# A change to a kernel

A Trainium2 kernel in Tile. Each change is traced through the code before it is run; then its result is given, and at the end why.

## The inputs

From the reference program:

~~~python
D_MODEL = 1024
BATCH = 1
SEQ = 256
DEPTH = 2
GRID_W = 64
ROPE_THETA = 500000.0
Q_BLOCK = 128
A_HEADS = 4
A_HEAD_DIM = 64
A_ROT = A_HEAD_DIM // 4
A_Q = A_HEADS * 2 * A_HEAD_DIM
A_K = A_HEADS * 2 * A_HEAD_DIM
A_V = A_HEADS * 2 * A_HEAD_DIM
B_HEADS = 8
B_NOPE = 64
B_ROPE = 32
B_V = 64
B_Q_RANK = 256
B_KV_RANK = 128
C_HEADS = 16
C_HEAD_DIM = 64
C_WIDTH = C_HEADS * C_HEAD_DIM
NA_ROWS = 8
NA_COLS = 16
N_GROUPS = 4
EXPERTS_PER_GROUP = 8
N_EXPERTS = N_GROUPS * EXPERTS_PER_GROUP
TOP_K = 2
D_EXPERT = 512
MOE_BLOCK = 128
DN_ALPHA = (2 * DEPTH) ** 0.25
DN_BETA = (8 * DEPTH) ** -0.25
LN_EPS = 1e-5
RMS_EPS = 1e-6
EVEN_IN = A_Q + A_K + A_V + B_Q_RANK + B_KV_RANK + B_ROPE
EVEN_SPLITS = (A_Q, A_Q + A_K, A_Q + A_K + A_V, A_Q + A_K + A_V + B_Q_RANK,
               A_Q + A_K + A_V + B_Q_RANK + B_KV_RANK)
EVEN_OUT = A_HEADS * 2 * A_HEAD_DIM + B_HEADS * B_V
N_EVEN = (DEPTH + 1) // 2
N_ODD = DEPTH // 2
DEPTH_2 = 1
D_MIX = D_MODEL
D_LRU = D_MIX // 2
def setup_inputs(seed=0):
    out = dict(first_inputs(seed))
    for name, value in second_inputs(seed + 1).items():
        if name != "x":
            out[name + "_2"] = value
    return out
def setup_inputs(seed=0):
    import zlib
    import numpy as np
    out = dict(_drawn_inputs(seed))
    spreads = {}
    factors = {'even_lam_k2': 3.211,
     'even_subln_g': 5.215,
     'even_q_norm_g': 8.0,
     'even_kv_norm_g': 8.0,
     'odd_rel_bias': 23.407,
     'b_router_group': 4.393,
     'b_router_expert': 6.351,
     'lru_gate_a_b_2': 31.081,
     'lru_gate_x_b_2': 8.0,
     'ret_norm_gain_2': 3.044,
     'ffn_conv_b_2': 4.514,
     'lru_norm_gain_2': 2.892,
     'norm2_gain_2': 3.235}
    for name, (base, spread) in spreads.items():
        noise = np.random.default_rng([zlib.crc32(name.encode()), seed]).standard_normal(out[name].shape)
        drawn = base * np.exp(spread * noise) if base else spread * noise
        out[name] = __import__('jax').numpy.asarray(drawn.astype(out[name].dtype))
    for name, factor in factors.items():
        out[name] = (out[name] * factor).astype(out[name].dtype)
    return out
~~~

## The kernel

This version passes the check below. Parts that the changes do not touch are left out, as marked.

~~~python
import math
from contextlib import ExitStack
import numpy as np
import concourse.bass as bass
import concourse.tile as tile
from concourse import mybir
from concourse.bass import ds
from concourse._compat import with_exitstack
F32 = mybir.dt.float32
F32R = mybir.dt.float32r
BF = mybir.dt.bfloat16
I32 = mybir.dt.int32
# ... lines 13 to 37 left out
for _n, _w in (("cw", 16), ("cb", 4), ("ba", 4), ("bx", 4), ("lam", 4), ("lg", 4), ("rg", 4),
# ... lines 39 to 43 left out
ROWS = ["ln1_g0", "ln1_b0", "ln2_g0", "ln2_b0", "ln1_g1", "ln1_b1", "ln2_g1", "ln2_b1", "n1", "n2", "fin"]
@with_exitstack
def two_blocks(ctx, tc, I, out, dbg=None):
    nc = tc.nc
    PSUM = bass.MemoryType.PSUM
    ctx.enter_context(tc.manual_schedule())
    keep = ctx.enter_context(tc.tile_pool(name="keep", bufs=1))
    ringp = ctx.enter_context(tc.tile_pool(name="ring", bufs=NSLOT))
    tiny = ctx.enter_context(tc.tile_pool(name="tiny", bufs=2))
    ca = keep.tile([128, CA_W], F32, name="ca")
    rows = keep.tile([128, 256], F32, name="rows")
    res = keep.tile([128, 2, 1024], F32, name="res")
    ttp = ctx.enter_context(tc.tile_pool(name="tt", bufs=1))
    def fresh():
        nonlocal thi, tlo
        t = ttp.tile([128, 4096], F32R, tag="tt", name="tokT")
# ... lines 60 to 71 left out
    def flat(n, i=None):
        a = I[n] if i is None else I[n][i]
        w = a.shape[1]
# ... lines 75 to 83 left out
    def expert_chunks(l):
        wg, wu, wd = I["w_gate"], I["w_up"], I["w_down"]
        for e in range(NE):
            for s in range(2):
                g = wg[l, e].rearrange("(p k) f -> p k f", k=8)[:, 4 * s:4 * s + 4, :]
                u = wu[l, e].rearrange("(p k) f -> p k f", k=8)[:, 4 * s:4 * s + 4, :]
                ix["gu", l, e, s] = add_chunk((slice(0, 2048), "p (k f) -> p k f", g),
# ... lines 91 to 110 left out
    for i in range(6):
        ix["up", 2 * i] = flat("up", 2 * i)
        ix["down", i] = flat("down", i)
        ix["up", 2 * i + 1] = flat("up", 2 * i + 1)
    ring = {}
    state = {"next": 0, "hold": 0, "tt": None, "last": 0}
    def issue(into=None):
# ... lines 118 to 122 left out
        for sl, pat, src in chunks[k]:
            d = t[:, sl]
            if pat:
                d = d.rearrange(pat, f=src.shape[2])
            nc.sync.dma_start(d, src)
        ring[k] = t
    def borrow(last):
        state["tt"], state["last"] = state["next"], last
        issue(ttp.tile([128, 4096], F32, tag="tt", name="ttr"))
# ... lines 132 to 151 left out
    def view(t, o, shape):
        n = 1
        for s in shape:
            n *= s
        a = t[:, o:o + n]
        if len(shape) == 2:
            a = a.rearrange("p (a b) -> p a b", b=shape[1])
        elif len(shape) == 3:
            a = a.rearrange("p (a b c) -> p a b c", b=shape[1], c=shape[2])
        return a
    def dump(name, ap):
        if dbg is not None and name in dbg:
# ... lines 164 to 168 left out
    def split(hi, lo, src):
        nc.scalar.activation(hi, src, AF.Copy)
        nc.vector.tensor_tensor(lo, src, hi.bitcast(F32), op=OP.subtract)
    def rstd_of(pool, ss, n, mean, eps, post=1.0, name="rstd"):
        v = pool.tile([128, n], F32, name=name + "v")
        nc.vector.tensor_scalar(v, ss, mean / post ** 2, eps / post ** 2, op0=OP.mult, op1=OP.add)
        r = pool.tile([128, n], F32, name=name)
        h = nhalf[:, :n] if n <= 4 else nhalf[:, 0:1].to_broadcast([128, n])
        nc.gpsimd.tensor_tensor(r, v, h, op=OP.pow)
        return r
    def cut(a, h):
        if isinstance(a, list):
            return a[h].rearrange("p (k q) -> p k q", q=128)
        if len(a.shape) == 3:
            return a[:, 4 * h:4 * h + 4, :]
        return a[:, h * 512:(h + 1) * 512].rearrange("p (k q) -> p k q", q=128)
    def nat(a, h):
# ... lines 186 to 195 stand in the diff
                                 start=True, stop=True)
            nc.scalar.activation(cut(dst, h), p.rearrange("p a (k q) -> p (a k) q", q=128), AF.Copy)
    def keep_warm(o, n, t):
        for _ in range(n):
            nc.tensor.matmul(o, ident, t, start=True, stop=True)
# ... lines 201 to 218 stand in the diff
            split(thi[:, g * 4:g * 4 + 4, c * 128:(c + 1) * 128],
                  tlo[:, g * 4:g * 4 + 4, c * 128:(c + 1) * 128], p)
            if g == 0 and between:
                r = between()
        return r
    class Pieces:
        def __init__(self, pool, order, nb, first=(), ahead=None):
            self.pool, self.ready, self.todo, self.nb = pool, [], list(order), nb
            self.n, self.first = 0, list(first)
            self.fill(ahead)
        def buf(self):
            if self.first:
                t = self.first.pop(0)
# ... lines 232 to 274 left out
    def form1(P, outs, W=None, lead=0, between=None):
        def mm(kt, c, w):
            s = slice(c * 128, c * 128 + 128)
            mm3(outs[c], thi[:, kt, s], tlo[:, kt, s], *w, kt == 0, kt == 7)
        ws = [P.next(False) for _ in range(lead)]
        for c in range(2):
            for kt in range(lead):
                mm(kt, c, ws[kt])
            if c == 0 and between:
                between()
        P.fill()
        for kt in range(8):
            if kt >= lead:
                w = P.next()
                for c in range(2):
                    mm(kt, c, w)
            if W:
                W.tick()
    def form2(P, o, W=None):
        for q in range(2):
            hi, lo = P.next()
# ... lines 296 to 301 left out
    def form_out(P, outs, rows, first, last, W=None):
        def mm(c, k, h, w):
            s = slice(c * 128, c * 128 + 128)
            mm3(outs[c][h], rows[k][0][:, s], rows[k][1][:, s], *w, first and k == 0, last and k == 3)
        order = [(k, h) for k in range(4) for h in range(2)]
        held = min(4, P.nb - 1) if last else 0
        for k, h in order[:8 - held]:
            w = P.next()
# ... lines 310 to 313 left out
        w = [P.next(False) for _ in range(held)]
# ... lines 315 to 319 left out
    def add_norm(outs, scale, us, g, b, junk, R):
# ... lines 321 to 325 left out
        def add(c):
            for h in range(2):
                r = res[:, c, h * 512:(h + 1) * 512]
                v.scalar_tensor_tensor(r, r, scale, outs[c][h], op0=OP.mult, op1=OP.add, accum_out=sums[:, c, h:h + 1])
        def centre(c):
            v.tensor_scalar(nmu[:, c:c + 1], sums[:, c, 0:1], sums[:, c, 1:2], -1.0 / 1024, op0=OP.add, op1=OP.mult)
            nc.scalar.activation(junk, res[:, c, :], AF.Square, bias=nmu[:, c:c + 1], accum_out=ss[:, c:c + 1])
            v.scalar_tensor_tensor(us[c], res[:, c, :], nmu[:, c:c + 1], g, op0=OP.add, op1=OP.mult)
            rs[c] = rstd_of(tiny, ss[:, c:c + 1], 1, 1.0 / 1024, LN_EPS, name=f"lnr{c}")
        def fin(c):
            v.scalar_tensor_tensor(res[:, c, :], us[c], rs[c], b, op0=OP.mult, op1=OP.add)
# ... lines 337 to 345 left out
        for _ in range(R.LEAD):
            next(t[0])
        for _ in t[0]:
            next(t[1])
        for _ in t[1]:
            pass
    def acc_norm(outs, us, g, b, junk, mid):
# ... lines 353 to 376 left out
        def fin(c):
            for h in range(2):
                v.scalar_tensor_tensor(cut(res[:, c, :], h), cut(us[c], h), R[c], cut(b, h), op0=OP.mult, op1=OP.add)
# ... lines 380 to 389 left out
    def rms_norm(c, g, u):
        ss = tiny.tile([128, 1], F32, name="rss")
        nc.scalar.activation(u[:, c, :], res[:, c, :], AF.Square, accum_out=ss)
# ... lines 393 to 395 left out
        for h in range(2):
            nc.vector.scalar_tensor_tensor(cut(u[:, c, :], h), cut(res[:, c, :], h), r, cut(g, h), op0=OP.mult, op1=OP.mult)
        yield
    RB = {}
    def router_bias(l, bank):
        wr = cav("wr").rearrange("p (l k f) -> p l k f", l=2, k=8)[:, l]
        p = bank([36], "rbp")
        for k in range(8):
            nc.tensor.matmul(p[0:36, 0:1], wr[:, k, :], cav("lb")[:, l * 8 + k:l * 8 + k + 1], start=k == 0, stop=k == 7)
        t = tiny.tile([36, 1], F32, name="rbc", bufs=1)
        nc.vector.tensor_copy(t, p[0:36, 0:1])
        yield
        p = bank([36], "rbp")
        nc.tensor.matmul(p, t.to_broadcast([36, 128]), ident[0:36, 0:36], start=True, stop=True)
        RB[l] = tiny.tile([128, 36], F32, name=f"rtb{l}", bufs=1)
        nc.vector.tensor_tensor(RB[l], p, cav("br").rearrange("p (l f) -> p l f", l=2)[:, l], op=OP.add)
        yield
    class Route:
# ... lines 414 to 421 left out
        def logits(self, c, u):
# ... lines 423 to 430 left out
            if c == 0:
                self.spare = self.bank([256], "wup")
            keep_warm(self.spare, 1, rows)
            for k in range(8):
                nc.tensor.matmul(o, x[k // 4][:, k % 4, :], self.wr[:, k, :], start=k == 0, stop=k == 7)
            if c:
                keep_warm(self.spare, 8, rows)
# ... lines 438 to 483 left out
                nc.scalar.activation(W[:, c], self.E[:, c], AF.Exp, bias=nm[:, c])
            for c in range(2):
                v.tensor_tensor_reduce(out=W[:, c], in0=W[:, c], in1=self.A[:, c], scale=1.0, scalar=0.0,
                                       op0=OP.mult, op1=OP.add, accum_out=den[:, c])
            v.tensor_tensor(den, den, sg, op=OP.mult)
            v.reciprocal(den, den)
            for c in range(2):
                v.tensor_scalar(W[:, c], W[:, c], den[:, c], None, op0=OP.mult)
            return W
    trib = keep.tile([128, 128], BF, name="trib")
    onesb = keep.tile([128, 1], BF, name="onesb")
    lneps = keep.tile([128, 1], F32, name="lneps")
    nc.vector.memset(lneps, LN_EPS)
# ... lines 497 to 505 stand in the diff
            for a, i in (("x", 0), ("w", 0), ("x", 1), ("w", 1), ("x", 2), ("x", 3), ("w", 2), ("w", 3)):
                if a == "x":
                    nc.sync.dma_start(xT[:, 2 * i:2 * i + 2, :], I["xT"][:, 2 * i:2 * i + 2, :])
                else:
                    nc.sync.dma_start(t[:, 832 * i:832 * i + 832], I["ev_in4"][:, 832 * i:832 * i + 832])
            ce = pool.tile([128, CE_W], F32, name="ce")
            def cev(n):
                o, w = CE[n]
                return ce[:, o:o + w]
            sa, sb, sc = scratch("sa"), scratch("sb"), scratch("sc")
            so = scratch("so", F32R)
            wb = piece_bufs(1, "wbe")
            issue()
# ... lines 519 to 523 left out
            nc.sync.dma_start(rows, I["rows"])
# ... lines 525 to 537 left out
            P = Pieces(wb + [pool.tile([128, 2, 512], F32R, name="wb4")], whole(ix["ev", 3], 416) + whole(ix["ev", 0]) + whole(ix["ev", 1]) + whole(ix["ev", 2])
                       + whole(ix["evo", 1]) + whole(ix["evo", 0]), 5, ahead=0)
            for i in range(4):
                split(thi[:, 2 * i:2 * i + 2], tlo[:, 2 * i:2 * i + 2], xT[:, 2 * i:2 * i + 2])
                P.fill(min(2 * i + 2, 4))
            for c in range(2):
                nc.sync.dma_start(res[:, c, :], I["x"][c * 128:(c + 1) * 128, :])
            W = Weave()
# ... lines 546 to 556 left out
            def rope(dst, src, tab, nh, half, c):
# ... lines 558 to 562 left out
                nc.vector.tensor_tensor(a, src, C, op=OP.mult)
                nc.vector.tensor_tensor(b, src, S, op=OP.mult)
                nc.vector.tensor_tensor(dst[:, :, 0:half], a[:, :, 0:half], b[:, :, half:], op=OP.add)
                nc.vector.tensor_tensor(dst[:, :, half:], a[:, :, half:], b[:, :, 0:half], op=OP.add)
            ta = cev("ropea").rearrange("p (c s d) -> p c s d", c=2, s=2)
            tb = cev("ropeb").rearrange("p (c s d) -> p c s d", c=2, s=2)
            def qk_evac(j, c, o):
                src = o.rearrange("p (h d) -> p h d", d=64)
                dst = qk_tok[:, j, c, :].rearrange("p (h d) -> p h d", d=64)
                nc.scalar.activation(dst[:, :, 16:], src[:, :, 16:], AF.Copy)
                rope(dst[:, :, 0:16], src[:, :, 0:16], ta, 8, 8, c)
# ... lines 574 to 765 left out
            gb = view(sa, 0, [2, 1024])
            put(37, load_row, "ln1_g0", gb[:, 0, :])
            put(37, load_row, "ln1_b0", gb[:, 1, :])
# ... lines 769 to 772 left out
            rb = router_bias(0, bank)
            for t in (38, 40):
                put(t, next, rb)
            o = [bank([416], "hl") for _ in range(2)]
            form1(P, o, W)
            l_norm(o)
            for j in range(2):
                o = [bank([512], "hq") for _ in range(2)]
                form1(P, o, W)
                for c in range(2):
                    qk_evac(j, c, o[c])
            o = [bank([512], "hv") for _ in range(2)]
            form1(P, o, W)
            nc.scalar.activation(v_d[:, 0, :], o[0], AF.Copy)
            nc.vector.tensor_copy(v_d[:, 1, :], o[1])
            mo = [[bank([512], "mo") for _ in range(2)] for _ in range(2)]
            form_out(P, mo, rows_of(lhi, llo, 0), True, False, W)
            W.flush()
            issue()
            nc.vector.tensor_copy(trib, cav("tri"))
            nc.vector.tensor_copy(onesb, cav("ones"))
            form_out(P, mo, rows_of(thi, tlo, 0), False, True)
            add_norm(mo, ALPHA, [sa[:, 1024 * c:1024 * c + 1024] for c in (2, 3)], gb[:, 0, :], gb[:, 1, :],
                     ce.bitcast(BF)[:, 0:1024], R)
            for _ in range(2):
                issue()
            borrow(ix["dn", 0, NE - 4])
            dump("x1_0", res)
            return R
    R = even()
    if dbg is not None and "x1_0" in dbg:
        return
# ... lines 805 to 824 stand in the diff
            cnt = pool.tile([128, 1], F32, name="cnt")
            cnti = pool.tile([128, 1], I32, name="cnti")
            posT = pool.tile([32, 256], BF, name="posT")
            identa = pool.tile([128, 128], F32, name="identa")
            selb = pool.tile([32, 32], BF, name="selb")
            def gates():
                W = G["w"] = R.gates()
                v.scalar_tensor_tensor(over, pos, float(CAP) + 0.5, W, op0=OP.is_gt, op1=OP.mult)
                v.tensor_copy(cnti, cnt)
# ... lines 834 to 844 stand in the diff
                t = G[g] = pool.tile([128, 2, 2, 64], F32, name="oneh")
                for c in range(2):
                    v.tensor_tensor(t[:, c], pos[:, c, 2 * g:2 * g + 2, None].to_broadcast([128, 2, 64]),
# ... lines 848 to 862 stand in the diff
                                         start=c == 0, stop=c == 1)
                    if k == 2:
                        yield
                d = xg[:, u * 4:(u + 1) * 4]
                if u:
                    nc.scalar.activation(d, p, AF.Copy)
                else:
# ... lines 870 to 881 stand in the diff
                    for k in range(4):
                        kt = half * 4 + k
                        for j in range(2):
                            nc.tensor.matmul(gu[j * 64:(j + 1) * 64], xg[:, kt, s], t[:, :, k, j * 256:(j + 1) * 256],
# ... lines 886 to 892 stand in the diff
                        scatter(e // 2 - 1, 0)
                h = pool.tile([128, 256], F32, name="h", bufs=1)
                nc.scalar.activation(h, gu[:, 0, :], AF.Silu)
# ... lines 896 to 902 stand in the diff
                t = pool.tile([128, 256], F32, name="pm")
                v.tensor_scalar(t, p, cav("slot"), WS.pop(g), op0=OP.is_equal, op1=OP.mult)
# ... lines 905 to 917 stand in the diff
                        nc.tensor.matmul(y[c * 64:(c + 1) * 64], hT[:, k % 2, (k // 2) * 64:(k // 2) * 64 + 64],
                                         t[:, k, c * 512:(c + 1) * 512], start=k == 0, stop=k == 3)
                done(ix["dn", l, e])
                for c in range(2):
                    d = ys[e % 2 * 64:e % 2 * 64 + 64, c, :]
                    if c == e % 2:
                        nc.scalar.activation(d, y[c * 64:(c + 1) * 64], AF.Copy)
                    else:
                        v.tensor_copy(d, y[c * 64:(c + 1) * 64])
            def scatter(g, m):
                for c in range(2):
                    nc.tensor.matmul(acc[m][c], PM[g][:, m * 128:(m + 1) * 128], ys[:, c, :], start=g == 0, stop=g == NE // 2 - 1)
            def overflow():
                f = ttp.tile([128, 4096], F32, tag="tt", name="ovf")
                ox = f[:, 0:1024].rearrange("p (k q) -> p k q", k=8)
                ow = f[:, 1024:1536]
# ... lines 934 to 941 stand in the diff
                    for c in range(2):
                        for g in range(2):
                            for k in range(4):
                                nc.tensor.transpose(p4[:, k, :], res[:, c, (g * 4 + k) * 128:(g * 4 + k + 1) * 128], ident)
                            v.tensor_copy(ox[:, g * 4:g * 4 + 4], p4)
                        with tc.For_i(0, NE, 1) as e:
                            wg = I["w_gate"][l][ds(e, 1)].rearrange("o (p k) f -> (o p) k f", k=8)
                            wu = I["w_up"][l][ds(e, 1)].rearrange("o (p k) f -> (o p) k f", k=8)
                            wd = I["w_down"][l][ds(e, 1)].rearrange("o (k p) f -> (o p) k f", p=128)
                            v.tensor_copy(oc, over[:, c, ds(e, 1)])
                            for fh in range(2):
                                fs = slice(fh * 256, fh * 256 + 256)
                                for k in range(8):
                                    nc.gpsimd.dma_start(ow[:, 0:256], wg[:, k, fs])
                                    nc.gpsimd.dma_start(ow[:, 256:512], wu[:, k, fs])
                                    nc.tensor.matmul(gu, ox[:, k, :], ow,
                                                     start=k == 0, stop=k == 7)
                                nc.scalar.activation(oh[:, fs], gu[:, 0:256], AF.Silu)
                                v.tensor_tensor(oh[:, fs], oh[:, fs], gu[:, 256:512], op=OP.mult)
                            v.tensor_scalar(oh, oh, oc, None, op0=OP.mult)
                            for k in range(4):
                                nc.tensor.transpose(p4[:, k, :], oh[:, k * 128:(k + 1) * 128], ident)
                            v.tensor_copy(hT, p)
                            for dh in range(2):
                                for k in range(4):
                                    nc.gpsimd.dma_start(ow, wd[:, k, dh * 512:(dh + 1) * 512])
                                    nc.tensor.matmul(acc[c][dh], hT[:, k * 128:(k + 1) * 128], ow, start=False, stop=False)
# ... lines 969 to 975 stand in the diff
                                         G[0][:, c].rearrange("p a b -> p (a b)"), start=c == 0, stop=c == 1)
                if i:
                    nc.scalar.activation(xg[:, 2:4], p, AF.Copy)
                else:
                    v.tensor_copy(xg[:, 0:2], p)
            for e in range(NE):
                g = e // 2
                if e == NE - 4:
                    state["hold"] = 1
                elif e == NE - 1 - (keep_slots - 2) // 3:
                    state["hold"] += keep_slots - 1
                if e % 2 and e + 1 < NE:
                    onehot(g + 1)
                gate_up(e)
                f = iter(())
                if e == 0:
                    places()
                elif e == NE - 2:
                    f = rows_in((bname, lb), *([("n1", u1)] * l))
                    next(f)
                elif e % 2 and e < NE - 1:
                    if e == NE - 3:
# ... lines 998 to 1004 stand in the diff
                    next(f)
                if e and e % 2 == 0:
                    scatter(g - 1, 1)
                d = down(e)
                next(d)
                next(f, None)
                if e % 2 == 0:
                    slot_weights(g)
# ... lines 1013 to 1019 stand in the diff
                        for c in range(2):
                            nc.tensor.matmul(acc[m][c], identa, nat(res[:, m, :], c), start=False, stop=False)
                next(d, None)
            fresh()
# ... lines 1024 to 1030 stand in the diff
                if l:
                    next(n[0])
                yield
                if l:
# ... lines 1035 to 1041 stand in the diff
                acc_norm(acc, [u0, u1], lg, lb, junk, tokens0())
                ctx[2].fill(2)
            else:
# ... lines 1045 to 1051 stand in the diff
                    next(n[1])
            return ctx
    def pre_odd(s1):
        s2 = scratch("o2", F32R)
        wb = piece_bufs(1, "wbo")
        order = whole(ix["odv", 0]) + whole(ix["odv", 1])
        for i in range(16):
            k, o = _qk_at(i)
            order += [(ix["odq", k], o + 512 * j, 512, i == 15 and j == 1) for j in range(2)]
        return s1, s2, Pieces(wb, order + whole(ix["odo", 0]) + whole(ix["odo", 1]), 5, ahead=1)
    N = moe(0, R, "ln2_g0", "ln2_b0", 3, pre_odd)
    dump("x2_0", res)
    if dbg is not None and "x2_0" in dbg:
        return
# ... lines 1066 to 1075 stand in the diff
            ohi, olo = view(s2, 0, [8, 256]), view(s2, 2048, [8, 256])
            nc.gpsimd.memset(s1[:, 2048:3072], 0.0)
            load_row("ln1_g1", s1[:, 3072:4096])
            W = Weave()
            mask = pool.tile([128, 2, 40], BF, name="mask")
            v.tensor_copy(mask, cav("mask").rearrange("p (a b) -> p a b", a=2))
            idb = pool.tile([128, 128], BF, name="idb")
            v.tensor_copy(idb, ident)
            QK, S, SM, PT = {}, {}, {}, {}
            def scores(i):
                q = QK.pop(i)
                b = [bank([2, 160], "sc") for _ in range(2)]
                for c in range(2):
                    for hh in range(2):
# ... lines 1090 to 1137 left out
                                         start=kc == 0, stop=kc == 1)
                hi, lo = (t[:, i, :].rearrange("p (r c q) -> p c r q", r=4, c=2) for t in (ohi, olo))
                split(hi, lo, o.rearrange("p (c r q) -> p c r q", c=2, r=4))
            for i in range(8):
                t = 21 + 4 * i
                W.put(t, scores, i)
                for hh in range(2):
                    h = 2 * i + hh
                    W.put(t, biased, h)
                    W.put(t + 1, exps, h)
                    W.put(t + 2, divide, h)
                    W.put(t + 4, pT, h)
                W.put(t + 6, outp, i)
# ... lines 1151 to 1157 stand in the diff
                q = pool.tile([128, 2, 256], F32, tag="qk", name="qk", bufs=2)
                o = bank([256], "qp")
                form2(P, o, W)
                nc.scalar.activation(q[:, 0].rearrange("p (c r q) -> p c r q", c=2, r=4),
                                     o.rearrange("p (r c q) -> p c r q", r=4, c=2), AF.Copy, scale=0.125)
                o = bank([256], "kp")
                form2(P, o, W)
                v.tensor_copy(q[:, 1], o)
                QK[i] = q
            mo = [[bank([512], "mo") for _ in range(2)] for _ in range(2)]
            form_out(P, mo, rows_of(ohi, olo, 0), True, False, W)
# ... lines 1169 to 1175 stand in the diff
            for _ in range(3):
                issue()
            dump("x1_1", res)
            return R
    R = odd(*N)
    if dbg is not None and "x1_1" in dbg:
        return
    def pre_mixer2(m1):
        wb = piece_bufs(2, "wb2")
        m = [scratch("m0"), m1, scratch("m2"), scratch("m3"), scratch("m4", F32R)]
        order = [x for i in (4, 0, 2, 3, 1, 5) for x in whole(ix["in2", i])]
        order += [x for i in range(2) for x in whole(ix["out2", i])]
        for p in range(25):
            if p < 24:
                order += whole(ix["up", p // 2])[4 * (p % 2):4 * (p % 2) + 4]
            if p:
                i = (p - 1) % 4
                order += whole(ix["down", (p - 1) // 4])[2 * i:2 * i + 2]
        P = Pieces(wb, order, 7, ahead=1)
        return {"m": m, "P": P, "u": view(m[3], 2048, [2, 1024])}
    N = moe(1, R, "ln2_g1", "ln2_b1", 7, pre_mixer2)
    dump("x2_1", res)
    if dbg is not None and "x2_1" in dbg:
# ... lines 1199 to 1208 stand in the diff
                o, w = CS[n]
                return cs[:, o:o + w]
            xpad = view(s[0], 0, [4, 259])
            xc = view(s[0], 1036, [4, 256])
            gl = view(s[0], 2060, [4, 256])
            ta, th, tx, av = (view(s[1], 1024 * i, [4, 256]) for i in range(4))
            qr, kr = (view(s[2], 1024 * i, [4, 256]) for i in range(2))
            vv = view(s[2], 2048, [2, 512])
            gs = view(s[2], 3072, [2, 512])
            g = s[3][:, 0:1024]
            u = view(s[3], 2048, [2, 1024])
            def c4(name):
                return pool.tile([128, 4], F32, name=name)
# ... lines 1222 to 1250 left out
            W = Weave()
# ... lines 1252 to 1296 left out
            def lru_y(i):
                v.scalar_tensor_tensor(th[:, i, :], th[:, i, :], csv("lg")[:, i:i + 1], YR["b"], op0=OP.mult, op1=OP.mult)
# ... lines 1299 to 1311 left out
            def scores(h):
                o = bank([384], "st")
# ... lines 1314 to 1317 left out
            def ret_out(h):
                if not oo:
                    oo.extend(bank([4, 128], "oo") for _ in range(2))
# ... lines 1321 to 1340 left out
                v.tensor_tensor(yt[:, c, :], oc[:, c].rearrange("p h e -> p (h e)"), gs[:, c, :], op=OP.mult)
            def ret_T(i):
                p = bank([2, 256], "yT")
                for k in range(2):
                    for c in range(2):
                        nc.tensor.transpose(p[:, k, c * 128:(c + 1) * 128], yt[:, c, (2 * i + k) * 128:(2 * i + k + 1) * 128], ident)
                for k in range(2):
                    h = 2 * i + k
                    rg = csv("rg")[:, h:h + 1]
                    nc.scalar.activation(thi[:, 4 + h, :], p[:, k, :], AF.Copy, scale=rg)
                    v.scalar_tensor_tensor(tlo[:, 4 + h, :], p[:, k, :], rg, thi[:, 4 + h, :].bitcast(F32),
                                           op0=OP.mult, op1=OP.subtract)
            P.fill(4)
# ... lines 1354 to 1360 stand in the diff
                put(13 + 3 * i, lru_gate, i)
                put(15 + 3 * i, lru_a, i)
                put(31 + i, lru_scan, i)
                put(36 + 2 * i, lru_z, i)
                put(46 + i // 2, lru_y, i)
            for i in range(2):
                put(19 + 6 * i, lru_sq, i)
                put(21 + 6 * i, lru_in, i)
            put(29, lru_sqrt)
            put(44, lru_ss)
            put(45, lru_rb)
            for n in range(8):
                put(20 + 2 * n, rot, n)
# ... lines 1374 to 1385 left out
            for i in range(4):
                o = bank([256], "xl")
                form2(P, o, W)
                lru_conv(i, o)
            for n in range(8):
                o = bank([256], "qk")
                form2(P, o, W)
                raw[n] = rawb[n % 4]
                nc.scalar.activation(raw[n], o, AF.Copy)
            for i in range(4):
                o = bank([256], "gl")
                form2(P, o, W)
                nc.scalar.activation(gl[:, i, :], o, AF.Gelu_apprx_tanh)
            o = [bank([512], "gp") for _ in range(2)]
            form1(P, o, W)
            for c in range(2):
                nc.scalar.activation(gs[:, c, :], o[c], AF.Silu)
            wo = [[bank([512], "wo") for _ in range(2)] for _ in range(2)]
            form_out(P, wo, rows_of(yhi, ylo, 0), True, False, W)
            W.flush()
            form_out(P, wo, rows_of(thi, tlo, 1), False, True)
            ss = pool.tile([128, 2, 2], F32, name="hss")
            junk = s[3][:, 1024:1536]
            def add(c, h):
                r = res[:, c, h * 512:(h + 1) * 512]
                v.tensor_tensor(r, r, wo[c][h], op=OP.add)
                nc.scalar.activation(junk, r, AF.Square, scale=1.0 / 32, accum_out=ss[:, c, h:h + 1])
            def spread(c):
                r = pool.tile([128, 1], F32, name=f"hr{c}")
                nc.gpsimd.tensor_scalar(r, ss[:, c, 0:1], ss[:, c, 1:2], RMS_EPS, op0=OP.add, op1=OP.add)
                nc.gpsimd.tensor_tensor(r, r, nhalf[:, 0:1], op=OP.pow)
                d = pool.tile([128, 128], F32, name=f"hd{c}")
                nc.scalar.activation(d, ident, AF.Copy, scale=r)
                return d
            def gained(c):
                v.tensor_tensor(u[:, c, :], res[:, c, :], g, op=OP.mult)
            warm = bank([256], "wup")
            add(0, 0)
            add(0, 1)
            gained(0)
            d = spread(0)
# ... lines 1427 to 1456 stand in the diff
                    v.scalar_tensor_tensor(a[:, 1:256], o[:, 0:255], fw[:, j, p, 1:2], a[:, 1:256], op0=OP.mult, op1=OP.add)
                    v.scalar_tensor_tensor(a[:, 2:256], o[:, 0:254], fw[:, j, p, 0:1], a[:, 2:256], op0=OP.mult, op1=OP.add)
                    t.append(a)
                nc.scalar.activation(t[0], t[0], AF.Gelu_apprx_tanh)
                v.tensor_tensor(t[0], t[0], t[1], op=OP.mult)
                hi = pool.tile([128, 256], F32R, name="mhi", bufs=2)
                lo = pool.tile([128, 256], F32R, name="mlo", bufs=2)
                split(hi, lo, t[0])
                M[p] = (hi, lo)
            def dn(p):
                hi, lo = M.pop(p)
                for h in range(2):
                    wh, wl = P.next()
                    for c in range(2):
                        s = slice(c * 128, c * 128 + 128)
                        mm3(acc[c][h], hi[:, s], lo[:, s], wh, wl, p == 0, p == 23)
            for p in range(25):
                if p < 24:
                    up(p)
# ... lines 1476 to 1479 left out
            for c in range(2):
                for h in range(2):
                    r = res[:, c, h * 512:(h + 1) * 512]
                    v.tensor_tensor(r, r, acc[c][h], op=OP.add)
                nc.scalar.activation(junk, res[:, c, :], AF.Square, accum_out=ss[:, c:c + 1])
                r = rstd_of(pool, ss[:, c:c + 1], 1, 1.0 / 1024, RMS_EPS, name=f"fr{c}")
                v.scalar_tensor_tensor(res[:, c, :], res[:, c, :], r, fing, op0=OP.mult, op1=OP.mult)
                nc.sync.dma_start(out[c * 128:(c + 1) * 128, :], res[:, c, :])
    csb = ring[ix["cs"]]
    with tc.tile_pool(name="blk2", bufs=1) as pool2:
# ... lines 1490 to 1498 left out
def layout(v):
    f = np.float32
    A = {}
    def ch1(w):
        k, m = w.shape
        return np.ascontiguousarray(w.reshape(8, 128, m // 512, 512).transpose(2, 1, 0, 3)).reshape(m // 512, 128, 4096)
    def ch2(w):
        k, m = w.shape
# ... lines 1507 to 1531 left out
    A["up"] = np.ascontiguousarray(w.transpose(3, 1, 4, 2, 0, 5)).reshape(12, 128, 4096)
# ... lines 1533 to 1576 left out
    A["rows"] = R
# ... lines 1578 to 1583 left out
    rb = v["odd_rel_bias"][0]
    b = np.where(ok[None], rb[:, np.broadcast_to(ro, ok.shape), np.clip(co, 0, 30)], np.float32(0)).reshape(16, 128, 192)
# ... lines 1586 to 1595 left out
    for n, k in (("cb", "lru_conv_b_2"), ("ba", "lru_gate_a_b_2"), ("bx", "lru_gate_x_b_2"), ("lam", "lru_lambda_2"),
                 ("lg", "lru_norm_gain_2"), ("rg", "ret_norm_gain_2")):
# ... lines 1598 to 1610 left out
    lg = np.log1p(-np.exp2(-5.0 - np.arange(4)))
# ... lines 1612 to 1614 left out
    for h in range(4):
        d[:, h, 0:256] = np.where(ii >= jj, np.exp(np.maximum(ii - jj, 0) * lg[h]), 0)
# ... lines 1617 to 1620 left out
def kernel(**inputs):
# ... lines 1622 to 1625 left out
    I = {k: nc.dram_tensor(k, a.shape, mybir.dt.from_np(a.dtype), kind="ExternalInput").ap() for k, a in arrays.items()}
# ... lines 1627 to 1631 left out
~~~

## The check

Each version is built for the chip and then run in the instruction-level simulator with its race detector on. The run must end, and the outputs must be finite and agree with the reference within bounds. A version can fail by a data race, a semaphore race, a deadlock, NaN or inf, wrong values, a read of memory that it has not written, or a refusal by the build. The simulator fills memory that was never written with NaN and refuses most reads of bytes that still belong to an earlier tile. Tile gives a tile its slot at its first write; tiles of one tag take their slots in the order in which the code first writes them, while other ready work may be reordered; a deadlock over slots is found when the kernel is built.

## Change 1, to the kernel above

~~~diff
--- before.py
+++ after.py
@@ -186,10 +186,17 @@
         if len(a.shape) == 2:
             a = a.rearrange("p (k q) -> p k q", k=8)
         return a[:, :, 64 * h:64 * h + 64].rearrange("p k q -> p q k")
-    def bcast_row(ps_pool, name, dst):
+    psum = ctx.enter_context(tc.tile_pool(name="psum", bufs=1, space=PSUM))
+    turn = {}
+    def bank(shape, name, of=range(8)):
+        of = tuple(of)
+        k = turn.get(of, 0)
+        turn[of] = k + 1
+        return psum.tile([128] + shape, F32, tag=f"b{of[k % len(of)]}", name=name)
+    def bcast_row(name, dst, of=range(8)):
         r = ROWS.index(name)
         for h in range(2):
-            p = ps_pool.tile([128, 2, 256], F32, tag="b", name="bcp")
+            p = bank([2, 256], "bcp", of)
             for q in range(2):
                 k = r * 4 + h * 2 + q
                 nc.tensor.matmul(p[:, q, :], ident[:, k:k + 1].to_broadcast([128, 128]), rows,
@@ -201,18 +208,18 @@
     def load_row(name, dst):
         r = ROWS.index(name)
         nc.sync.dma_start(dst, I["gains"][r:r + 1, :].partition_broadcast(128))
-    def to_T(ps_pool, src, c):
+    def to_T(src, c, of=range(8)):
         for g in range(2):
-            p = ps_pool.tile([128, 4, 128], F32, tag="b", name="ttp")
+            p = bank([4, 128], "ttp", of)
             for k in range(4):
                 kt = g * 4 + k
                 nc.tensor.transpose(p[:, k, :], src[:, kt * 128:(kt + 1) * 128], ident)
             split(thi[:, g * 4:g * 4 + 4, c * 128:(c + 1) * 128],
                   tlo[:, g * 4:g * 4 + 4, c * 128:(c + 1) * 128], p)
-    def to_T_scaled(ps_pool, src, d, c, between=None):
+    def to_T_scaled(src, d, c, between=None, of=range(8)):
         r = None
         for g in range(2):
-            p = ps_pool.tile([128, 4, 128], F32, tag="b", name="ttp")
+            p = bank([4, 128], "ttp", of)
             for k in range(4):
                 kt = g * 4 + k
                 nc.tensor.matmul(p[:, k, :], src[:, kt * 128:(kt + 1) * 128], d, start=True, stop=True)
@@ -497,9 +504,6 @@
     def even():
         with ExitStack() as st:
             pool = st.enter_context(tc.tile_pool(name="ev", bufs=1))
-            ps = st.enter_context(tc.tile_pool(name="evps", bufs=8, space=PSUM))
-            def bank(shape, name):
-                return ps.tile([128] + shape, F32, tag="b", name=name)
             xT = res.rearrange("p c (k q) -> p (c k) q", q=256)
             t = ringp.tile([128, 4096], F32, tag="r", name="r0")
             ring[ix["ev", 3]], state["next"] = t, 1
@@ -805,20 +809,17 @@
     def moe(l, R, gname, bname, keep_slots, pre):
         with ExitStack() as st:
             pool = st.enter_context(tc.tile_pool(name=f"mo{l}", bufs=1))
-            accp = st.enter_context(tc.tile_pool(name=f"acc{l}", bufs=1, space=PSUM))
-            ps = st.enter_context(tc.tile_pool(name=f"mps{l}", bufs=2, space=PSUM))
-            def bank(shape, name, tag="b", bufs=2):
-                return ps.tile([128] + shape, F32, tag=tag, name=name, bufs=bufs)
+            B, GU, Y = (4, 5), (6,), (7,)
             v = nc.vector
             A = R.A
-            pp = bank([3, 32], "posp", "y", 1)
+            pp = bank([3, 32], "posp", Y)
             ones = onesb.to_broadcast([128, 128])
             nc.tensor.matmul(pp[:, 0], trib, A[:, 0], start=True, stop=True)
             nc.tensor.matmul(pp[:, 1], ones, A[:, 0], start=True, stop=False)
             nc.tensor.matmul(pp[:, 1], trib, A[:, 1], start=False, stop=True)
             nc.tensor.matmul(pp[:, 2], ones, A[:, 0], start=True, stop=False)
             nc.tensor.matmul(pp[:, 2], ones, A[:, 1], start=False, stop=True)
-            keep_warm(bank([256], "wup", "gu", 1), 2, rows)
+            keep_warm(bank([256], "wup", GU), 2, rows)
             pos = pool.tile([128, 2, 32], F32, name="pos")
             v.scalar_tensor_tensor(pos, pp[:, 0:2], 1.0, A, op0=OP.add, op1=OP.mult)
             over = pool.tile([128, 2, 32], F32, name="over")
@@ -834,11 +835,11 @@
                 nc.gpsimd.tensor_scalar(identa, ident, ALPHA, None, op0=OP.mult)
             def places():
                 v.tensor_copy(selb, ident[0:32, 0:32])
-                p = bank([2, 128], "ptp")
+                p = bank([2, 128], "ptp", B)
                 for c in range(2):
                     nc.tensor.transpose(p[0:32, c, :], pos[:, c, :], ident)
                 v.tensor_copy(posT, p[0:32].rearrange("p a b -> p (a b)"))
-            acc = [[accp.tile([128, 512], F32, name=f"acc{m}{c}") for c in range(2)] for m in range(2)]
+            acc = [[bank([512], f"acc{m}{c}", (2 * m + c,)) for c in range(2)] for m in range(2)]
             WS, G = {}, {}
             xg = pool.tile([128, 8, 128], F32, name="xg")
             def onehot(g):
@@ -848,15 +849,15 @@
                                     cav("iota")[:, None, :].to_broadcast([128, 2, 64]), op=OP.is_equal)
             def slot_weights(g):
                 t = G.pop(g)
-                w = bank([1], "wsp")
+                w = bank([1], "wsp", B)
                 for j in range(2):
                     for c in range(2):
                         nc.tensor.matmul(w[j * 64:(j + 1) * 64], t[:, c, j], G["w"][:, c, 2 * g + j:2 * g + j + 1],
                                          start=c == 0, stop=c == 1)
                 WS[g] = pool.tile([128, 1], F32, name="wslot", bufs=2)
                 v.tensor_copy(WS[g], w)
-            def gather(g, u, tag="b"):
-                p = bank([4, 128], "gap", tag, 2 if tag == "b" else 1)
+            def gather(g, u, of=B):
+                p = bank([4, 128], "gap", of)
                 for k in range(4):
                     for c in range(2):
                         nc.tensor.matmul(p[:, k, :], res[:, c, (u * 4 + k) * 128:(u * 4 + k + 1) * 128], G[g][:, c].rearrange("p a b -> p (a b)"),
@@ -870,12 +871,12 @@
                     v.tensor_copy(d, p)
             def rows_in(*a):
                 for x in a:
-                    bcast_row(ps, *x)
+                    bcast_row(*x, B)
                 yield
             H, PM = {}, {}
             ys = pool.tile([128, 2, 512], F32, name="ys")
             def gate_up(e):
-                gu = bank([2, 256], "gu", "gu", 1)
+                gu = bank([2, 256], "gu", GU)
                 s = slice(e % 2 * 64, e % 2 * 64 + 64)
                 for half in range(2):
                     t = ring[ix["gu", l, e, half]].rearrange("p (m k f) -> p m k f", m=2, k=4)
@@ -886,7 +887,7 @@
                                              start=kt == 0, stop=kt == 7)
                     done(ix["gu", l, e, half])
                     if half == 0 and e == 0:
-                        for _ in gather(0, 1, "y"):
+                        for _ in gather(0, 1, Y):
                             pass
                         gates()
                     if half == 0 and e > 0 and e % 2 == 0:
@@ -896,7 +897,7 @@
                 v.tensor_tensor(h, h, gu[:, 1, :], op=OP.mult)
                 H[e] = h
             def place(g):
-                p = bank([256], "plp")
+                p = bank([256], "plp", B)
                 for j in range(2):
                     k = 2 * g + j
                     nc.tensor.matmul(p[j * 64:(j + 1) * 64], selb[:, k:k + 1].to_broadcast([32, 64]), posT, start=True, stop=True)
@@ -905,13 +906,13 @@
                 PM[g] = t
             def down(e):
                 h = H.pop(e)
-                p = bank([2, 128], "hTp")
+                p = bank([2, 128], "hTp", B)
                 for i in range(2):
                     nc.tensor.transpose(p[:, i, :], h[:, i * 128:(i + 1) * 128], ident)
                 hT = pool.tile([128, 2, 128], F32, name="hT", bufs=1)
                 nc.scalar.activation(hT, p, AF.Copy)
                 yield
-                y = bank([512], "y", "y", 1)
+                y = bank([512], "y", Y)
                 t = ring[ix["dn", l, e]].rearrange("p (k f) -> p k f", k=4)
                 for k in range(4):
                     for c in range(2):
@@ -934,8 +935,8 @@
                 oh = f[:, 1536:2048]
                 oc = pool.tile([128, 1], F32, name="oc")
                 hT = f[:, 2048:2560]
-                gu = bank([512], "gu", "gu", 1)
-                p = bank([512], "ovt")
+                gu = bank([512], "gu", GU)
+                p = bank([512], "ovt", B)
                 p4 = p.rearrange("p (k q) -> p k q", k=4)
                 n = nc.values_load(cnti[0:1, 0:1], min_val=0, max_val=256)
                 with tc.If(n > CAP):
@@ -969,7 +970,7 @@
             onehot(0)
             v.tensor_reduce(cnt, pp[:, 2], axis=AX.X, op=OP.max)
             for i in range(2):
-                p = bank([2, 128], "gap")
+                p = bank([2, 128], "gap", B)
                 for k in (2 * i, 2 * i + 1):
                     for c in range(2):
                         nc.tensor.matmul(p[:, k % 2, :], res[:, c, k * 128:(k + 1) * 128],
@@ -998,7 +999,7 @@
                         overflow()
                         lns = scratch(f"ln{l}")
                         u0, u1, lg, lb = (lns[:, 1024 * i:1024 * i + 1024] for i in range(4))
-                        bcast_row(ps, gname, lg)
+                        bcast_row(gname, lg, B)
                     for _ in gather(g + 1, 0):
                         pass
                     f = gather(g + 1, 1)
@@ -1013,7 +1014,7 @@
                     place(g)
                 if l == 0 and e in (8, 9):
                     if e == 8:
-                        rb = router_bias(1, bank)
+                        rb = router_bias(1, lambda *a: bank(*a, B))
                     next(rb)
                 if e == 6:
                     for m in range(2):
@@ -1024,7 +1025,7 @@
             ctx = pre(lns)
             for m in range(2):
                 scatter(NE // 2 - 1, m)
-            spare = bank([512], "wup", "gu", 1)
+            spare = bank([512], "wup", GU)
             keep_warm(spare, 7 if l else 3, lb[:, 0:512])
             junk = xg[:, 0:4, :]
             def tokens0():
@@ -1035,7 +1036,7 @@
                     next(n[0])
                     next(n[0])
                 else:
-                    to_T(ps, res[:, 0, :], 0)
+                    to_T(res[:, 0, :], 0, B)
                     keep_warm(spare, 2, lb[:, 0:512])
                 yield
             if l == 0:
@@ -1045,7 +1046,7 @@
                 U = ctx["u"]
                 n = [rms_norm(c, u1, U) for c in range(2)]
                 acc_norm(acc, [u0, U[:, 1, :]], lg, lb, junk, tokens0())
-                to_T(ps, U[:, 0, :], 0)
+                to_T(U[:, 0, :], 0, B)
                 keep_warm(spare, 2, lb[:, 0:512])
                 ctx["P"].fill(2)
                 for _ in range(3):
@@ -1066,10 +1067,7 @@
     def odd(s1, s2, P):
         with ExitStack() as st:
             pool = st.enter_context(tc.tile_pool(name="od", bufs=1))
-            ps = st.enter_context(tc.tile_pool(name="odps", bufs=8, space=PSUM))
             v = nc.vector
-            def bank(shape, name):
-                return ps.tile([128] + shape, F32, tag="b", name=name)
             P.pool.append(pool.tile([128, 2, 512], F32R, name="wb4"))
             V = view(s1, 0, [2, 1024])
             PB = [[view(s1, 2048 + 512 * i + 256 * c, [4, 64]) for c in range(2)] for i in range(2)]
@@ -1151,7 +1149,7 @@
             R = Route(1, bank, lambda: pool.tile([128, 2, 256], F32, tag="pTs", name="xT", bufs=2))
             for hf in range(2):
                 o = [bank([512], "vp") for _ in range(2)]
-                form1(P, o, W, 0 if hf else 2, lambda: None if hf else to_T(ps, res[:, 1, :], 1))
+                form1(P, o, W, 0 if hf else 2, lambda: None if hf else to_T(res[:, 1, :], 1))
                 for c in range(2):
                     nc.scalar.activation(V[:, c, hf * 512:(hf + 1) * 512], o[c], AF.Copy)
             for i in range(8):
@@ -1169,7 +1167,7 @@
             W.flush()
             borrow(ix["dn", 1, NE - 4])
             gb = view(s1, 2048, [2, 1024])
-            bcast_row(ps, "ln1_b1", gb[:, 0, :])
+            bcast_row("ln1_b1", gb[:, 0, :])
             form_out(P, mo, rows_of(ohi, olo, 1), False, True)
             junk = pool.tile([128, 1024], BF, tag="qk", name="junk", bufs=2)
             add_norm(mo, ALPHA, [s1[:, 1024 * c:1024 * c + 1024] for c in range(2)], gb[:, 1, :], gb[:, 0, :], junk, R)
@@ -1199,10 +1197,7 @@
         return
     def mixer2(pool):
         with ExitStack() as st:
-            ps = st.enter_context(tc.tile_pool(name="m2ps", bufs=8, space=PSUM))
             v = nc.vector
-            def bank(shape, name):
-                return ps.tile([128] + shape, F32, tag="b", name=name)
             s, P = N["m"], N["P"]
             cs = csb
             def csv(n):
@@ -1354,7 +1349,7 @@
             put = W.put
             put(2, softplus)
             o = [bank([512], "vp") for _ in range(2)]
-            form1(P, o, W, 4, lambda: to_T(ps, u[:, 1, :], 1))
+            form1(P, o, W, 4, lambda: to_T(u[:, 1, :], 1))
             for c in range(2):
                 nc.scalar.activation(vv[:, c, :], o[c], AF.Copy)
             for i in range(4):
@@ -1427,30 +1422,28 @@
             add(1, 0)
             add(1, 1)
             gained(1)
-            d = to_T_scaled(ps, u[:, 0, :], d, 0, lambda: spread(1))
+            d = to_T_scaled(u[:, 0, :], d, 0, lambda: spread(1))
             dump("h2", res)
             keep_warm(warm, 1, rc)
-            to_T_scaled(ps, u[:, 1, :], d, 1)
+            to_T_scaled(u[:, 1, :], d, 1)
             keep_warm(warm, 2, rc)
             P.fill()
             for _ in range(5):
                 issue()
     def ffn(pool):
         with ExitStack() as st:
-            accp = st.enter_context(tc.tile_pool(name="fa", bufs=1, space=PSUM))
-            ps = st.enter_context(tc.tile_pool(name="fps", bufs=4, space=PSUM))
             v = nc.vector
             P = N["P"]
             o, w = CS["fw"]
             fw = csb[:, o:o + w].rearrange("p (s i k) -> p s i k", s=2, k=3)
             o, w = CS["fb"]
             fb = csb[:, o:o + w].rearrange("p (s i) -> p s i", s=2)
-            acc = [[accp.tile([128, 512], F32, name=f"fa{c}{h}") for h in range(2)] for c in range(2)]
+            acc = [[bank([512], f"fa{c}{h}", (2 * c + h,)) for h in range(2)] for c in range(2)]
             M = {}
             def up(p):
                 t = []
                 for j in range(2):
-                    o = ps.tile([128, 256], F32, tag="b", name="up")
+                    o = bank([256], "up", (4, 5, 6, 7))
                     form2(P, o)
                     a = pool.tile([128, 256], F32, name=f"fc{j}", bufs=2)
                     nc.scalar.activation(a, o, AF.Identity, scale=fw[:, j, p, 2:3], bias=fb[:, j, p:p + 1])
~~~

### Trace

1. Hunks in order.
 - A kernel-wide PSUM pool `psum`, `bufs=1`, with tags `b0`..`b7`. `bank(shape, name, of)` picks the tag by a counter kept per `of` tuple.
 - `bcast_row`, `to_T` and `to_T_scaled` lose `ps_pool` and call `bank`.
 - `even`, `odd` and `mixer2`: the 8-slot pool with the single tag `"b"` is removed, and calls fall to `of=range(8)`.
 - `moe`: `acc` goes to b0..b3, `B`=(4,5), `GU`=(6,), `Y`=(7,). All local `bank` calls get a set, and `router_bias` gets a lambda.
 - `ffn`: `acc` goes to b0..b3, and `up` rotates over b4..b7.

2. Space and names. There are eight tags of one slot each. The largest shapes are `[512]`, `[2,256]`, `[4,128]`, all 2048 bytes, one bank. The Trainium skill's PSUM page gives 8 banks of 2 KiB per partition, so the pool takes exactly 16 KiB. Every phase pool named in the diff is removed, so nothing printed asks for a ninth bank. `tuple(range(8))` is hashable, and `of=range(8)` as a default is not consumed, since a range can be iterated again. `bcast_row(*x, B)` with x=`(bname, lb)` gives name, dst, of. `("n1", u1)` does the same. `router_bias` calls `bank([36], "rbp")`, and the lambda adds `B`. These close.

3. `moe`. Does a two-bank rotation over `B` meet a bank that is still held? For odd e, `gather(g+1, 0)` is run to its end, taking say b4. Then `f = gather(g+1, 1)` takes b5 and is suspended at `k == 2`. `down(e)` takes `hTp` on b4, whose previous tile has already been copied to `xg`. `next(f, None)` then finishes b5. Only one other B tile comes between the halves of the gather, so b5 is not asked for again. For even e the order is `hTp` (after `ptp` at e=0 and the `bcp` tiles at `NE - 2`), then `wsp`, then `plp` and possibly `rbp`, each consumed at once by a copy or a `tensor_scalar`. `y` on b7 is copied to `ys` inside `down` before the next `y`. `pp` on b7 is read by `v.tensor_reduce(cnt, pp[:, 2]...)` before `gather(0, 1, Y)` writes b7. `overflow` takes b6 for `gu` after the previous `gu` was consumed. This part closes.

4. `acc` in `moe`. b0..b3 were last used by `odd` or `even` with the full set. Those tiles are read by the `add_norm` vector operations and router copies, which stand before the scatter matmuls in the code. The first write of `acc` waits for them and nothing waits back. This closes for any router tile whose use is finished on return.

5. `ffn`. `acc` on b0..b3 is held for the whole loop, while `up` cycles b4, b5, b6, b7. Each `up` tile is read by its own activation and the two `scalar_tensor_tensor` lines before the fourth later call. This closes. The sets were separated here precisely because `acc` is long-lived.

6. `odd`, `even` and `mixer2` have long-lived tiles as well, but no separate set. Before the change a tile of tag `"b"` could take whichever of eight slots was free at its first write. Now the tag, and so the bank, is fixed by the call count modulo 8. Question: is any tile still in use when the eighth later call of the full set comes round to its bank?

7. `odd`, at the end of the projection loop. The lines are
 `QK[i] = q`
 `mo = [[bank([512], "mo") for _ in range(2)] for _ in range(2)]`
 `form_out(P, mo, rows_of(ohi, olo, 0), True, False, W)`.
 Let the counter be m at this point. `mo[0][0]`, `mo[0][1]`, `mo[1][0]`, `mo[1][1]` get banks m, m+1, m+2, m+3 (mod 8). With `last=False`, `held=0`, so the first piece is (k=0, h=0) and its first matmul writes `mo[0][0]`, which takes bank m. Its group stays open, since `last and k == 3` is false in the first `form_out`. It ends only in `form_out(P, mo, rows_of(ohi, olo, 1), False, True)`, after which `add` in `add_norm` reads it.

8. Which calls fall between those two `form_out` calls? `scores(7)` does `q = QK.pop(i)`, and `QK[7]` is assigned immediately before the `mo` line, with no tick between. So `scores(7)` cannot have run before `mo` was made. Its line `b = [bank([2, 160], "sc") for _ in range(2)]` takes m+4 and m+5 at the earliest. `outp(7)` is put at t+6, after `scores(7)`, and its matmul output ends with `start=kc==0, stop=kc==1`. The line making that `o` is left out, but the local `ps` no longer exists and the matmul must target PSUM, so it is a `bank` call: m+6. `pT` for h=14 and 15 is put at t+4; its lines are left out and it can only add calls. All of this has been run by the end of `W.flush()`, before the second `form_out`. Then `bcast_row("ln1_b1", gb[:, 0, :])` makes two more calls, m+7 and m+8.

9. m+8 is bank m. Even counting none for `pT`, the second `bcp` tile carries the same tag as `mo[0][0]`. By ticks the excess is larger. Two `form1` give 16 ticks. If each `form2` ticks once per piece, eight rounds give 32, so the loop ends near 48, and `outp(6)` at 45+6=51 also falls after `mo`. The wrap then comes inside the first `form_out` or the flush.

10. Could the order be rescued? The tag has one slot. The wrapped tile's first write is a PE matmul standing before the second `form_out`. It needs `mo[0][0]` released, and release depends on all accessors of `mo[0][0]`, among them PE matmuls of the second `form_out` and the vector `add`. Those matmuls stand later on the same PE queue, and under `manual_schedule` the code order holds. The Trainium skill's TensorE page also says matmuls start and complete in program order. So the earlier matmul waits for the later one: a cycle over the slot. Before the change four of eight slots were held and four kept being freed, so no cycle formed.

11. Remaining places. `even` makes `mo` with the full set and then runs `form_out` with `W` and a flush. How many bank calls its woven items make is left out. In `mixer2`, `oo` is two banks kept from the first `ret_out` over later heads, while `scores(h)` makes `"st"` banks and each `form2` takes another. `wo` is held over the flush in the same manner. These may meet the same cycle, possibly earlier in `even`, with the same outcome.

12. Weighing. Space, operands, argument passing, and the `moe` and `ffn` sets close. The fixed rotation over eight one-slot tags runs into the open `mo` accumulators of `odd` on every schedule. It cannot turn into overwritten data, because the slot wait comes first. The forecast is a slot deadlock, found when the kernel is built.

Verdict before the run: it deadlocks (chance of passing: 5 in 100).

### Result

The version deadlocked.

~~~text
DeadlockException: Deadlock detected!
Tile lvp_339 (needed by I-340, InstMatmult from kernel.py::658) is waiting for a slot of tag 'b2' of pool 'psum' (bufs=1); all of that tag's slots are held by hq_231.
If the tiles on a line above must be live at the same time, raise bufs= for their tag or give some of them another tag.
  line 1621, in kernel: with tile.TileContext(nc) as tc:
~~~

## Trying a fix

The question in step 6 is the fault, but the run meets it in `even`, at another tile than the `mo` tiles that step 11 suspected. `lvp_339`, needed by `I-340`, waits for the one slot of tag `b2`, held by `hq_231`. An `hq` tile is accumulated through `form1(P, o, W)` and read only afterwards, by `qk_evac`. Between its pieces `W.tick()` runs woven work, where `lvp` is likely made; its line is left out. The tag line `b{of[k % len(of)]}` gives every eighth full-set call the same bank, even while other banks are free. The repair must give out any free bank at the first write. Separate sets for `hq` or `mo` alone could leave `oo` and hidden tiles exposed, so the common allocator is mended.

~~~diff
--- before.py
+++ after.py
@@ -187,11 +187,7 @@
             a = a.rearrange("p (k q) -> p k q", k=8)
         return a[:, :, 64 * h:64 * h + 64].rearrange("p k q -> p q k")
-    psum = ctx.enter_context(tc.tile_pool(name="psum", bufs=1, space=PSUM))
-    turn = {}
+    psum = ctx.enter_context(tc.tile_pool(name="psum", bufs=8, space=PSUM))
     def bank(shape, name, of=range(8)):
-        of = tuple(of)
-        k = turn.get(of, 0)
-        turn[of] = k + 1
-        return psum.tile([128] + shape, F32, tag=f"b{of[k % len(of)]}", name=name)
+        return psum.tile([128] + shape, F32, tag="b", name=name)
     def bcast_row(name, dst, of=range(8)):
         r = ROWS.index(name)
~~~

One kernel-wide pool stays, with eight one-bank slots of one tag, 16 KiB in all. `even`, `odd` and `mixer2` regain their former eight shared slots. In `moe` the old limits were 4 + 2 + 1 + 1, in `ffn` 4 + 4, so at most eight tiles are live there too. The `of` arguments remain but no longer choose a bank. The remaining risk is a wait that goes wrong where phases now share slots, or inside the `tc.If` of `overflow`. Chance of passing: 82 in 100.

The patched version passed the check.

The run confirms that the kernel-wide pool passes the check with eight slots under one tag; it was not run on a chip. The patch cures the fault and keeps the pool across phases, but gives up the fixed banks: every `of` argument is now inert. "The repair must give out any free bank" is too strong: sets that separate every long-lived tile could also serve. That woven work makes `lvp` is a guess at left-out lines.

## Why change 1 failed

Tiles of one slot must not overlap in this way: a first write cannot wait for a use of the holder that stands behind it on the same engine when the order is manual. A call counter knows nothing of how long a tile stays in use. Before the change, `even` took its banks from one tag `"b"` with eight slots, so short-lived tiles reused released banks around a long-lived one. The woven lines are left out, so the exact call count between the two tiles cannot be formed from the print.

On a chip. The build stops while the instructions are being ordered, so no program exists and nothing reaches a chip.

The trace in hindsight. The trace found the rule, a fixed rotation returning to a bank still in use, but worked it out on `mo` in `odd`. The first stop is in `even`, which step 11 named as possibly earlier, through `mo`; the holder reported there is an `hq` tile. Steps 8 and 9 count four `mo`, two `sc`, one `outp` and two `bcp` tiles, nine calls, so the last shares the first bank. Step 8 rests on left-out lines for `outp` and `pT`, and step 9 on an assumed tick count. The `odd` cycle of step 12 was not reached by the failing run, and the patched version removes the fixed tags that it needs. The pass also bears out step 2: one pool of eight banks fits.

To carry over. When a shared tag with several slots is split into one-slot tags chosen by a call counter, count the allocations, woven ones included, made while each tile is still in use; as many later calls as there are tags bring its bank round again.
